# A change to a kernel

A Trainium2 kernel in raw Bass. Each change is traced through the code before it is run; then its result is given, and at the end why.

## The inputs

From the reference program:

~~~python
D_MODEL = 1024
BATCH = 1
SEQ = 512
DEPTH = 1
CHUNK = 64
N_MEM = 256
HEAD_DIM = 64
FOX_HEADS = 8
CHUNK_HEADS = 8
FOX_WIDTH = FOX_HEADS * HEAD_DIM
CHUNK_WIDTH = CHUNK_HEADS * HEAD_DIM
IN_COLS = 3 * FOX_WIDTH + FOX_HEADS + 3 * CHUNK_WIDTH
Q_BLOCK = 128
LEFT_CHUNKS = 8
REL_CLIP = 128
NUM_REL = CHUNK + REL_CLIP
MEM_HEADS = 4
MEM_HEAD_DIM = D_MODEL // MEM_HEADS
D_FF = -(-8 * D_MODEL // 768) * 256
EPS = 1e-6
NEG_INF = -1e30
N_MIXERS = 3
ATTN_GROUPS = ((128, 1), (512, 4), (2048, 16))
ATTN_N_GROUPS = len(ATTN_GROUPS)
ATTN_HEADS_PER_GROUP = 8
ATTN_HEAD_DIM = 64
ATTN_BLOCK = 128
ATTN_GROUP_WIDTH = ATTN_HEADS_PER_GROUP * ATTN_HEAD_DIM
ATTN_IN_WIDTH = ATTN_N_GROUPS * 3 * ATTN_GROUP_WIDTH
CONV_CHANNELS = D_MODEL
CONV_WIDTH = 31
HGRN_EXPAND = 128
HGRN_HEADS = D_MODEL // HGRN_EXPAND
HGRN_KEY_DIM = HGRN_HEADS * HGRN_EXPAND
HGRN_HEAD_V = D_MODEL // HGRN_HEADS
HGRN_VALUE_DIM = HGRN_HEADS * HGRN_HEAD_V
HGRN_CHUNK = 64
FFN_HIDDEN = 2816
def setup_inputs(seed=0):
    out = dict(first_inputs(seed))
    for name, value in second_inputs(seed + 1).items():
        if name != "x":
            out[name + "_2"] = value
    return out
def setup_inputs(seed=0):
    import zlib
    import numpy as np
    out = dict(_drawn_inputs(seed))
    spreads = {}
    factors = {'mixer_norm_2': 8.0,
     'ffn_norm_2': 6.859,
     'attn_q_gain_2': 8.0,
     'attn_k_gain_2': 8.0,
     'ffn_conv_b_2': 7.098}
    for name, (base, spread) in spreads.items():
        noise = np.random.default_rng([zlib.crc32(name.encode()), seed]).standard_normal(out[name].shape)
        drawn = base * np.exp(spread * noise) if base else spread * noise
        out[name] = __import__('jax').numpy.asarray(drawn.astype(out[name].dtype))
    for name, factor in factors.items():
        out[name] = (out[name] * factor).astype(out[name].dtype)
    return out
~~~

## The kernel

This version passes the check below. Parts that the changes do not touch are left out, as marked.

~~~python
import concourse.bass as bass
from concourse import mybir
from contextlib import ExitStack
S = 512
D = 1024
KT = D // 128
N_MEM = 256
HEADS = 8
HW = 512
N_REL = 192
D_FF = 2816
FT = D_FF // 128
IN_COLS = 3080
EPS = 1e-6
NEG = -1e30
CHUNK = 2048
CREDIT = 4
# ... lines 18 to 47 left out
        self.before = i * (per * gemm.signals) + (gemm.signal0 + o * gemm.signals)
# ... lines 49 to 51 left out
        self.last = self.last_of_gemm and gemm.name == GEMMS[-1][0]
def over_chunks(eng, gemm, body):
# ... lines 54 to 56 left out
    turns = gemm.chunks // 2 - odd
# ... lines 58 to 64 left out
def two_blocks_kernel(nc, A, out):
    F, R = mybir.dt.float32, mybir.dt.float32r
    ALU, ACT, AX = mybir.AluOpType, mybir.ActivationFunctionType, mybir.AxisListType
    ds = bass.ds
# ... lines 69 to 91 left out
    with ctx:
        def sb(name, shape, dt=F):
            return ctx.enter_context(nc.sbuf_tensor(name, shape, dt))
        def sem(name):
            return ctx.enter_context(nc.semaphore(name))
        raw = sb("raw", [128, 2, CHUNK])
        w_hi = sb("w_hi", [128, 2, CHUNK], R)
        w_lo = sb("w_lo", [128, 2, CHUNK], R)
        a_hi = sb("a_hi", [128, KT, S], R)
        a_lo = sb("a_lo", [128, KT, S], R)
        x_t = sb("x_t", [128, KT, S])
# ... lines 103 to 111 stand in the diff
        rstd = sb("rstd", [128, S])
        vec = sb("vec", [128, 3 * 128])
        gate_bias = sb("gate_bias", [8, 1])
        eps = sb("eps", [128, 1])
        row_sq = sb("row_sq", [128, 8])
        row_std = sb("row_std", [128, 8])
        row_rstd = sb("row_rstd", [128, 8])
        neg_max = sb("neg_max", [128, 4])
        row_sum = sb("row_sum", [128, 4])
        row_recip = sb("row_recip", [128, 4])
        mod4 = sb("mod4", [128, 4])
        ps = ctx.enter_context(nc.psum_tensor("ps", [128, 8, 512], F))
        rel_dram = nc.dram_tensor("rel_dram", [HEADS, 640], F, kind="Internal").ap()
        def region(start, *shape):
            n = 1
            for d in shape:
                n *= d
            ap = arena[:, start:start + n]
            if len(shape) == 2:
                ap = ap.rearrange("p (a b) -> p a b", b=shape[1])
            return ap
        def flat(start, n):
            return arena[:, ds(start, n)]
        def pair_of_hidden(c):
            return flat(c * (2 * S), 2 * S).rearrange("p (a n) -> p a n", a=2)
        QK_1, V_1, REL, HEADS_1, Y_1, MEM_K, MEM_V, MEM_Q, V_2 = (
            0, 8192, 12288, 16384, 0, 8192, 10240, 0, 12288)
        qk_1 = region(0, 16, S)
# ... lines 140 to 145 stand in the diff
        y_1 = region(0, KT, S)
        mem_tok = region(4096, 2, D)
        mem_t = region(6144, KT, N_MEM)
        mem_k = region(8192, KT, N_MEM)
        mem_v = region(10240, 2, D)
        mem_q = region(0, KT, S)
        mem_q_pad = region(12288, 4, S)
        hidden = region(0, FT, S)
        y_ffn = region(12288, KT, S)
        gate_act = region(16384, 2, S)
        conv = region(17408, 4, S)
        qk_2 = region(0, 24, S)
        v_2 = region(12288, 12, HW)
# ... lines 159 to 170 stand in the diff
        x_flat = x_t[:, :, :].rearrange("p k n -> p (k n)")
        raw_loaded = [sem("raw_loaded_0"), sem("raw_loaded_1")]
        weights_hi = sem("weights_hi")
        weights_split = sem("weights_split")
        tile_done = sem("tile_done")
        freed = {"act": sem("freed_by_act"), "dve": sem("freed_by_dve")}
        x_loaded, mem_loaded, vec_loaded = sem("x_loaded"), sem("mem_loaded"), sem("vec_loaded")
        rel_loaded, rel_stored, rel_spread = sem("rel_loaded"), sem("rel_stored"), sem("rel_spread")
        out_stored = [sem("out_stored_0"), sem("out_stored_1")]
        const_step, const_ready, mask_step, mask_ready = (
# ... lines 181 to 187 stand in the diff
        q_padded = sem("q_padded")
        pad_cleared = sem("pad_cleared")
        row_step, heads_scaled = sem("row_step"), sem("heads_scaled")
        silu_done = sem("silu_done")
        hidden_written, hidden_hi, hidden_split = sem("hidden_written"), sem("hidden_hi"), sem("hidden_split")
        conv_base, conv_tap = sem("conv_base"), sem("conv_tap")
        dil_sq, dil_mean, dil_std, dil_rstd, dil_written = (
            sem(n) for n in ("dil_sq", "dil_mean", "dil_std", "dil_rstd", "dil_written"))
        x_block2, x_final = sem("x_block2"), sem("x_final")
        freed_down = sem("freed_down")
        out_turned, out_copied = sem("out_turned"), sem("out_copied")
        class Norm:
            def __init__(self, n):
                self.sq, self.mean, self.std, self.rstd, self.value, self.hi, self.ready = (
                    sem(f"{n}_{s}") for s in ("sq", "mean", "std", "rstd", "value", "hi", "ready"))
        norms = {n: Norm(n) for n in ("mix_pre", "mix_post", "mem_kv_pre", "mem_pre", "mem_post",
                                      "ffn_pre", "ffn_post", "mixer_2", "ffn_2")}
        class Turn:
            def __init__(self, n):
                self.turned, self.hi, self.read = sem(f"{n}_turned"), sem(f"{n}_hi"), sem(f"{n}_read")
        turns = {n: Turn(n) for n in ("x", "mem", "mix", "memo", "dil")}
# ... lines 209 to 213 left out
        class Units:
# ... lines 215 to 218 left out
            def last(self, p):
                return isinstance(p, int) and p == self.pairs - 1
            def padded(self, p, half):
                return p * (2 * self.pads) + (self.pads0 + (half + 1) * self.pads)
            def keys(self, u):
                return (u % 4 + 1) * 128
            def scores(self, u):
                return ps[:, 4 + u % 2, 0:self.keys(u)]
            def turned(self, u):
# ... lines 228 to 247 left out
        class Heads64(Units):
            def __init__(self, base, pads0, pads, q, v, out):
                super().__init__(base, pads0, pads, 4, 64)
                self.q, self.v, self.to = q, v, out
            def pad(self, dve, p, half):
                rows = slice(64 * half, 64 * half + 64)
# ... lines 254 to 270 stand in the diff
                return flat(p * 128 + (HEADS_1 + u % 4 * D + self.to + u // 4 * 64), 64)
        class MemoryHeads(Units):
            def keys(self, u):
                return N_MEM
            def pad(self, dve, p, half):
                dve.tensor_scalar(mem_q_pad[:, 2 * half:2 * half + 2, :],
                                  flat(p * (4 * S) + (MEM_Q + half * 2 * S), 2 * S).rearrange("p (a n) -> p a n", a=2),
                                  0.0625, None, ALU.mult).then_inc(q_padded, 1)
            def score(self, pe, p, u):
                half, i = u // 4, u % 4
                for k in range(2):
                    last = pe.matmul(self.scores(u), mem_q_pad[:, 2 * half + k, i * 128:(i + 1) * 128],
# ... lines 283 to 289 left out
        class DilatedHeads(Units):
            def keys(self, u):
                return 768
            def scores(self, u):
                b = 4 * (1 - u % 2)
                return ps[:, b:b + 2, :].rearrange("p b n -> p (b n)")[:, 0:768]
            def turned(self, u):
# ... lines 297 to 299 left out
            def pad(self, dve, p, half):
                rows = slice(64 * half, 64 * half + 64)
                for g in range(3):
                    dve.tensor_scalar(q_pad_2[rows, 3 * half + g, :], arena[rows, ds(p * S + 8 * g * S, S)], 0.125, None,
                                      ALU.mult).then_inc(q_padded, 1)
# ... lines 305 to 317 stand in the diff
            def out(self, p, u):
                return flat(p * S + (u % 4 * 128 + u // 4 * 64), 64)
        FOX = Heads64(CREDIT, 0, 2, 0, 0, 0)
        CHUNKED = Heads64(CREDIT + 32, 16, 1, 8, 4, HW)
        MEMORY = MemoryHeads(CREDIT + 64, 24, 1, 2, 256)
        DILATED = DilatedHeads(CREDIT + 80, 28, 3, 4, 64)
        block = ctx.enter_context(nc.Block())
        @block.sync
        def _(sp):
            def load_chunk(ch):
                sp.wait_ge(weights_split, ch.g + (CREDIT - 1))
# ... lines 329 to 340 left out
            for b in range(4):
                sp.dma_start(x_tok[:, b, :], A["x"][0, b * 128:(b + 1) * 128, :]).then_inc(x_loaded, 16)
            for name, *_ in GEMMS:
                over_chunks(sp, G[name], load_chunk)
            for b in range(4):
                sp.wait_ge(out_copied, b + 1)
                sp.dma_start(out[0, b * 128:(b + 1) * 128, :], out_tok[:, b % 2, :]).then_inc(out_stored[b % 2], 16)
            for b in range(2):
                sp.wait_ge(out_stored[b], 32)
# ... lines 350 to 383 stand in the diff
            def load_vectors():
                def rows(name, v):
                    n, at = v.shape[0] // 128, VEC[name]
                    act.dma_start(vec_rows[at % 128:at % 128 + n, at // 128, :],
                                  v.rearrange("(a n) -> a n", n=128)).then_inc(vec_loaded, 16)
                act.wait_ge(vec_cleared, 1)
                for name, key in (("mix_pre", "g_mix_pre"), ("mix_post", "g_mix_post"), ("mem_pre", "g_mem_pre"),
# ... lines 391 to 393 left out
                    rows(name, A[key][0])
                for tap in range(3):
                    rows(f"tap{tap}", A["ffn_conv_w_2"][0, tap])
                for name, key in (("q_gain", "attn_q_gain_2"), ("k_gain", "attn_k_gain_2")):
                    for half in range(2):
# ... lines 399 to 407 stand in the diff
                act.wait_ge(raw_loaded[ch.next_slot], ch.next_loads)
                if not ch.first:
                    act.wait_ge(tile_done, ch.before)
                act.activation(w_hi[:, ch.next_slot, :], raw[:, ch.next_slot, :], ACT.Copy).then_inc(weights_hi, 1)
# ... lines 412 to 418 left out
            def std_of(norm, tokens=S):
                act.wait_ge(norm.mean, KT)
                act.activation(std[:, 0:tokens], ps[:, 4, 0:tokens], ACT.Sqrt, bias=eps[:, :]).then_inc(norm.std, 1)
            def operand_hi(norm, tokens=S):
                for k in range(KT):
                    act.wait_ge(norm.value, k + 1)
                    act.activation(a_hi[:, k, 0:tokens], normed[:, k % 2, 0:tokens], ACT.Copy).then_inc(norm.hi, 1)
            def turned_hi(turn, tiles, gain, columns):
                for f in range(tiles):
                    act.wait_ge(turn.turned, f + 1)
                    act.activation(columns(a_hi, f), ps[:, 4 + f % 4, :].rearrange("p (r j) -> p r j", r=4),
                                   ACT.Identity, scale=1.0 if gain is None else gain(f)).then_inc(turn.hi, 1)
# ... lines 431 to 437 left out
            def feature_tiles(dst, first=0, tokens=S):
                return lambda ch, j, src: act.activation(
                    arena[:, ds(ch.c * (2 * tokens) + (dst + (first + j) * tokens), tokens)], src[:, 0:tokens], ACT.Copy)
            def token_tiles(dst, first):
                return lambda ch, j, src: act.activation(
                    dst[:, first + 2 * j:first + 2 * j + 2, ds(ch.c * 256, 256)],
                    src.rearrange("p (b n) -> p b n", b=2), ACT.Copy)
# ... lines 445 to 450 stand in the diff
                               accum_out=row_sum[:, u % 4:u % 4 + 1]).then_inc(probs_done, 1)
            def attention(units):
                units.pipeline(act, lead=lambda p, u: exps(units, p, u))
            act.sem_inc(freed["act"], CREDIT)
            act.sem_inc(probs_done, CREDIT)
            load_vectors()
            squares_of(norms["mix_pre"], x_t, ready=(turns["x"].read, 1))
            std_of(norms["mix_pre"])
            act.wait_ge(raw_loaded[0], 32)
            act.activation(w_hi[:, 0, :], raw[:, 0, :], ACT.Copy).then_inc(weights_hi, 1)
            operand_hi(norms["mix_pre"])
            z, e, u_ = probs[0:8, 0, 0:S], probs[0:8, 1, 0:S], probs_t[0:8, 0, 0:S]
# ... lines 463 to 468 stand in the diff
            act.wait_ge(gate_step, 1)
# ... lines 470 to 475 stand in the diff
            tiles_out("chunk_v", token_tiles(v_1, 4))
            attention(FOX)
            attention(CHUNKED)
            squares_of(norms["mem_kv_pre"], mem_t, N_MEM, ready=(turns["mem"].read, 1))
            std_of(norms["mem_kv_pre"], N_MEM)
            act.wait_ge(heads_done, CREDIT + 64)
            for b in range(4):
                for half in range(2):
# ... lines 484 to 486 left out
                    act.activation(squares[:, n % 2, :], heads_1[:, b, half * HW:(half + 1) * HW], ACT.Square,
                                   accum_out=row_sq[:, n:n + 1]).then_inc(row_step, 1)
            act.wait_ge(row_step, 8)
            act.activation(row_std[:, :], row_sq[:, :], ACT.Sqrt, scale=1.0 / HW, bias=eps[:, :]).then_inc(row_step, 1)
# ... lines 491 to 493 left out
            for k in range(KT):
                act.wait_ge(norms["mem_kv_pre"].value, k + 1)
                act.activation(a_hi[:, k, 0:N_MEM], mem_t[:, k, :], ACT.Copy).then_inc(norms["mem_kv_pre"].hi, 1)
# ... lines 497 to 513 left out
            def gate(ch):
                split_hi(ch)
                act.wait_ge(tile_done, ch.before + 1)
                act.wait_ge(hidden_written, ch.c + (CREDIT - 1))
                act.activation(gate_act[:, ch.o, :], ps[:, 2 * ch.o, :], ACT.Silu).then_inc(silu_done, 1)
            def rows_hi(ch):
                if not ch.last:
                    split_hi(ch)
                if not ch.last_of_gemm:
                    to = 2 * ((ch.o + 1) % 2)
                    act.activation(a_hi[:, to:to + 2, :], pair_of_hidden(ch.c + 1), ACT.Copy).then_inc(hidden_hi, 1)
            def first_rows_hi(gemm, written):
# ... lines 526 to 534 stand in the diff
            squares_of(norms["ffn_post"], y_ffn, ready=(freed_down, 1))
            std_of(norms["ffn_post"])
            squares_of(norms["mixer_2"], x_t, ready=(norms["ffn_post"].ready, 1))
            std_of(norms["mixer_2"])
            operand_hi(norms["mixer_2"])
            with act.Fori(0, 3) as grp:
                for c in range(6):
                    ch = Chunk(G["dil_in"], grp, 6, c)
                    split_hi(ch)
                    if c < 4:
                        for j in range(2):
                            t, n = 2 * c + j, 8 * grp + (2 * c + j)
                            act.wait_ge(tile_done, ch.before + (j + 1))
                            act.wait_ge(dil_mean, n - 1 + CREDIT)
                            act.activation(squares[:, t % 2, :], ps[:, t % 4, :], ACT.Square).then_inc(dil_sq, 1)
                            act.wait_ge(dil_mean, n + 1 + CREDIT)
                            act.wait_ge(dil_rstd, n + CREDIT)
                            act.activation(std[:, :], ps[:, 4 + t % 2, :], ACT.Sqrt, bias=eps[:, :]).then_inc(dil_std, 1)
# ... lines 553 to 561 left out
            def conv_gate(ch):
                split_hi(ch)
                for j in range(2):
                    act.wait_ge(tile_done, ch.before + (j + 1))
                    act.wait_ge(hidden_written, ch.c + (2 * CREDIT + FT - 1))
                    act.activation(conv[:, 2 * ch.o + j, :], ps[:, (ch.o * 2 + j) % 4, :], ACT.Identity,
                                   bias=vcol("conv_b", ch.c + j * FT), scale=vcol("tap2", ch.c + j * FT))\
# ... lines 569 to 575 left out
        def _(dve):
# ... lines 577 to 584 left out
            def operand(name, src, used, permute=False):
# ... lines 586 to 598 left out
                for k in range(KT):
# ... lines 600 to 602 left out
                    dve.tensor_tensor(a_lo[:, k, :], normed[:, k % 2, :], a_hi[:, k, :].bitcast(F),
                                      ALU.subtract).then_inc(norm.ready, 1)
            def residual(name, y):
                norm = norms[name]
                def value(k):
                    dve.scalar_tensor_tensor(out=y[:, k, :], in0=y[:, k, :], scalar=vcol(name, k), in1=rstd[:, :],
                                             op0=ALU.mult, op1=ALU.mult).then_inc(norm.value, 1)
                value(0)
                for k in range(KT):
# ... lines 612 to 614 left out
                    dve.tensor_tensor(x_t[:, k, :], x_t[:, k, :], y[:, k, :], ALU.add).then_inc(norm.ready, 1)
            def turned_lo(turn, tiles, gain, columns):
                for f in range(tiles):
# ... lines 618 to 620 left out
                    if gain is None:
                        dve.tensor_tensor(columns(a_lo, f), src, hi, ALU.subtract).then_inc(turn.read, 1)
                    else:
                        dve.scalar_tensor_tensor(out=columns(a_lo, f), in0=src, scalar=gain(f), in1=hi,
                                                 op0=ALU.mult, op1=ALU.subtract).then_inc(turn.read, 1)
            def splits(name):
                over_chunks(dve, G[name], split_lo)
            def pad(units, p, half):
                units.pad(dve, p, half)
            def lead(units):
                def f(p, u):
# ... lines 632 to 637 stand in the diff
                        pad(units, p + 1, u // 4)
                return f
            def turned_out(units):
                def f(p, u):
                    n = units.number(p, u)
                    dve.wait_ge(turned, n + 1)
                    dve.wait_ge(values_done, n - 1)
                    dve.tensor_copy(probs_t[:, u % 2, 0:units.keys(u)], units.turned(u)).then_inc(turned_read, 1)
                return f
            def heads_out(units):
                def f(p, u):
                    n = units.number(p, u)
                    dve.wait_ge(probs_done, n + 1)
                    dve.reciprocal(row_recip[:, u % 4:u % 4 + 1], row_sum[:, u % 4:u % 4 + 1]).then_inc(recip_done, 1)
                    dve.wait_ge(recip_done, n + 1)
                    dve.wait_ge(values_done, n + 1)
                    dve.tensor_scalar(units.out(p, u), ps[:, 2 + u % 2, 0:units.width], row_recip[:, u % 4:u % 4 + 1],
                                      None, ALU.mult).then_inc(heads_done, 1)
# ... lines 656 to 661 left out
            dve.memset(eps[:, :], EPS).then_inc(const_ready, 1)
# ... lines 663 to 670 left out
            for s in (max_done, turned_read, recip_done, heads_done):
                dve.sem_inc(s, CREDIT)
            for f in range(KT):
                dve.wait_ge(turns["x"].turned, f + 1)
                dve.tensor_copy(x_t[:, f, :], ps[:, 4 + f % 4, :]).then_inc(turns["x"].read, 1)
# ... lines 676 to 686 left out
            dve.wait_ge(gate_step, 2)
            dve.tensor_scalar(u_, e, 1.0, None, ALU.add).then_inc(gate_step, 1)
            dve.wait_ge(gate_step, 4)
            dve.tensor_scalar(r, u_, -1.0, None, ALU.add).then_inc(gate_step, 1)
            dve.wait_ge(gate_step, 5)
            dve.tensor_tensor(r, e, r, ALU.subtract).then_inc(gate_step, 1)
            dve.reciprocal(w, u_).then_inc(gate_step, 1)
            dve.wait_ge(gate_step, 7)
            dve.tensor_tensor(r, r, w, ALU.mult).then_inc(gate_step, 1)
            dve.wait_ge(gate_step, 8)
            dve.tensor_tensor(r, r, ln, ALU.add).then_inc(gate_step, 1)
            dve.wait_ge(gate_step, 9)
# ... lines 699 to 714 stand in the diff
            attention(FOX)
            attention(CHUNKED)
            for f in range(KT):
                dve.wait_ge(turns["mem"].turned, f + 1)
                dve.tensor_copy(mem_t[:, f, :], ps[:, 4 + f % 4, 0:N_MEM]).then_inc(turns["mem"].read, 1)
            rstd_of(norms["mem_kv_pre"], N_MEM)
            for k in range(KT):
                dve.scalar_tensor_tensor(out=mem_t[:, k, :], in0=mem_t[:, k, :], scalar=vcol("mem_kv_pre", k),
                                         in1=rstd[:, 0:N_MEM], op0=ALU.mult, op1=ALU.mult)\
# ... lines 724 to 727 left out
            for b in range(4):
                for half in range(2):
                    n = 2 * b + half
                    part = heads_1[:, b, half * HW:(half + 1) * HW]
                    dve.tensor_scalar(part, part, row_rstd[:, n:n + 1], None, ALU.mult).then_inc(heads_scaled, 1)
# ... lines 733 to 736 left out
            for k in range(KT):
                dve.wait_ge(norms["mem_kv_pre"].hi, k + 1)
                dve.tensor_tensor(a_lo[:, k, 0:N_MEM], mem_t[:, k, :], a_hi[:, k, 0:N_MEM].bitcast(F),
                                  ALU.subtract).then_inc(norms["mem_kv_pre"].ready, 1)
            rstd_of(norms["mix_post"])
# ... lines 742 to 747 stand in the diff
            dve.wait_ge(freed["act"], CREDIT + G["mem_q"].freed_end)
            attention(MEMORY)
            turned_lo(turns["memo"], KT, None, straight)
            splits("mem_o")
            rstd_of(norms["mem_post"])
# ... lines 753 to 755 left out
            def gated(ch):
# ... lines 757 to 759 left out
                dve.tensor_tensor(arena[:, ds(ch.c * S, S)], gate_act[:, ch.o, :],
                                  ps[:, 2 * ch.o + 1, :], ALU.mult).then_inc(hidden_written, 1)
                dve.wait_ge(hidden_written, ch.c + (CREDIT + 1))
                dve.sem_inc(freed["dve"], 2)
            def rows_lo(ch, base):
                if not ch.last:
                    split_lo(ch)
                if not ch.last_of_gemm:
                    to = 2 * ((ch.o + 1) % 2)
                    dve.wait_ge(hidden_hi, ch.c + (base + 2))
                    dve.tensor_tensor(a_lo[:, to:to + 2, :], pair_of_hidden(ch.c + 1),
                                      a_hi[:, to:to + 2, :].bitcast(F), ALU.subtract).then_inc(hidden_split, 1)
            def first_rows_lo(base):
                dve.wait_ge(hidden_hi, base + 1)
                dve.tensor_tensor(a_lo[:, 0:2, :], hidden[:, 0:2, :], a_hi[:, 0:2, :].bitcast(F),
                                  ALU.subtract).then_inc(hidden_split, 1)
            over_chunks(dve, G["ffn_up"], gated)
            first_rows_lo(0)
# ... lines 778 to 792 stand in the diff
                for c in range(6):
                    ch = Chunk(G["dil_in"], grp, 6, c)
                    split_lo(ch)
                    for j in range(2):
                        if c < 4:
                            t, n = 2 * c + j, 8 * grp + (2 * c + j)
                            dve.wait_ge(dil_std, n + 1)
                            dve.wait_ge(freed["dve"], ch.freed + (j + CREDIT))
                            dve.reciprocal(rstd[:, :], std[:, :]).then_inc(dil_rstd, 1)
                            dve.wait_ge(dil_rstd, n + 1 + CREDIT)
                            dve.scalar_tensor_tensor(
                                out=arena[:, ds(n * S, S)], in0=ps[:, t % 4, :],
                                scalar=vcol("q_gain" if c < 2 else "k_gain", grp), in1=rstd[:, :],
                                op0=ALU.mult, op1=ALU.mult).then_inc(freed["dve"], 1)
# ... lines 807 to 812 left out
            dve.wait_ge(freed["dve"], CREDIT + G["dil_in"].freed_end)
# ... lines 814 to 860 left out
        def _(pe):
# ... lines 862 to 873 left out
            def feature_major(name, previous, tokens=S, tiles=2, k_tiles=KT):
                enter(name, previous)
                by = G[name].freed_by
                def body(ch):
                    chunk_ready(ch)
                    whi, wlo = weights(ch.slot, k_tiles)
                    for j in range(tiles):
# ... lines 881 to 883 left out
                        for k in range(k_tiles):
                            last = three(ps[:, bank, 0:tokens], (whi[:, k, cols], wlo[:, k, cols]),
# ... lines 886 to 888 left out
            def token_chunk(ch, by, bank0, blocks):
                chunk_ready(ch)
                whi, wlo = weights(ch.slot, KT)
                for j in range(2):
                    pe.wait_ge(freed[by], ch.freed + (j + 1))
                    for h in range(blocks):
                        b = blocks * j + h
                        tok = slice(b * 128, b * 128 + 128)
                        for k in range(KT):
                            last = three(ps[:, (bank0 + j) % 4, h * 256:h * 256 + 256],
# ... lines 899 to 904 left out
            def down(name, previous, base):
                enter(name, previous)
                def body(ch):
# ... lines 908 to 910 left out
                    for k in range(2):
                        for j in range(8):
                            cols = slice(j * 128, j * 128 + 128)
                            at = 2 * (ch.o % 2) + k
                            last = three(ps[:, j, :], (whi[:, k, cols], wlo[:, k, cols]),
# ... lines 916 to 924 left out
            def turn(t, tiles, src, blocks=4):
                for f in range(tiles):
                    if f >= 4:
                        pe.wait_ge(t.read, f - 3)
                    for b in range(blocks):
                        last = pe.transpose(ps[:, 4 + f % 4, b * 128:(b + 1) * 128], src(f, b), ident[:, :])
# ... lines 931 to 939 left out
            def turn_probs(units):
                def f(p, u):
# ... lines 942 to 944 left out
                    for b in range(units.keys(u) // 128):
                        last = pe.transpose(units.turned(u)[:, b * 128:(b + 1) * 128],
# ... lines 947 to 949 left out
            def values(units):
                def f(p, u):
# ... lines 952 to 955 left out
                    for b in range(blocks):
                        last = pe.matmul(ps[:, 2 + u % 2, 0:units.width], probs_t[:, u % 2, b * 128:(b + 1) * 128],
# ... lines 958 to 962 left out
            for s in (scores_done, turned, values_done, dil_mean):
                pe.sem_inc(s, CREDIT)
            pe.wait_ge(const_ready, 6)
            for f in range(KT):
                if f >= 4:
                    pe.wait_ge(turns["x"].read, f - 3)
                for b in range(4):
                    if f == 0:
                        pe.wait_ge(x_loaded, 64)
                    last = pe.transpose(ps[:, 4 + f % 4, b * 128:(b + 1) * 128], x_tok[:, b, f * 128:(f + 1) * 128],
                                        ident[:, :])
                last.then_inc(turns["x"].turned, 1)
            pe.wait_ge(vec_loaded, 20 * 16)
            for t in range(3):
                pe.transpose(ps[:, 0, t * 128:(t + 1) * 128], vec_rows[:, t, :], ident[:, :]).then_inc(vec_turned, 1)
            pe.wait_ge(turns["x"].read, KT)
# ... lines 979 to 984 left out
            for k in range(KT):
                last = three(ps[:, 0, :], (whi[:, k, 0:128], wlo[:, k, 0:128]), (a_hi[:, k, :], a_lo[:, k, :]),
                             k == 0, k == KT - 1)
            last.then_inc(tile_done, 1)
            feature_major("fox_qk", "forget")
            token_major("fox_v", "fox_qk")
# ... lines 991 to 999 stand in the diff
            pe.wait_ge(turns["mem"].read, KT)
            means(norms["mem_kv_pre"], N_MEM)
            pe.wait_ge(norms["mem_kv_pre"].std, 1)
            pe.wait_ge(heads_scaled, 8)
            turn(turns["mix"], KT, lambda f, b: heads_1[:, b, f * 128:(f + 1) * 128])
            pe.wait_ge(turns["mix"].read, KT)
# ... lines 1006 to 1016 left out
            pe.wait_ge(heads_done, CREDIT + 80)
            turn(turns["memo"], KT, lambda f, b: heads_1[:, b, f * 128:(f + 1) * 128])
            pe.wait_ge(turns["memo"].read, KT)
# ... lines 1020 to 1035 left out
            with pe.Fori(0, 3) as grp:
                for c in range(6):
# ... lines 1038 to 1043 left out
                    for j in range(2):
# ... lines 1045 to 1047 left out
                        for k in range(KT):
                            last = three(ps[:, t % 4, :], (whi[:, k, cols], wlo[:, k, cols]),
                                         (a_hi[:, k, :], a_lo[:, k, :]), k == 0, k == KT - 1)
                        last.then_inc(tile_done, 1)
                        if t >= 1:
                            head_mean(8 * grp + (t - 1), t - 1)
# ... lines 1054 to 1060 stand in the diff
            pe.wait_ge(turns["dil"].read, 4)
            feature_major("dil_out", "dil_in", tiles=4, k_tiles=4)
            means(norms["ffn_2"])
            pe.wait_ge(norms["ffn_2"].ready, KT)
            feature_major("conv_up", "dil_out")
            down("conv_down", "conv_up", 11)
            for b in range(4):
# ... lines 1068 to 1071 left out
                for f in range(KT):
                    last = pe.transpose(ps[:, 2 * (b % 2) + f // 4, (f % 4) * 128:(f % 4 + 1) * 128],
                                        x_t[:, f, b * 128:(b + 1) * 128], ident[:, :])
                last.then_inc(out_turned, 1)
# ... lines 1076 to 1094 left out
~~~

## The check

Each version is built for the chip and then run in the instruction-level simulator with its race detector on. The run must end, and the outputs must be finite and agree with the reference within bounds. A version can fail by a data race, a semaphore race, a deadlock, NaN or inf, wrong values, a read of memory that it has not written, or a refusal by the build. The simulator fills memory that was never written with NaN and refuses most reads of bytes that still belong to an earlier tile. The race detector takes semaphore waits and drains, with what follows from them, as order. Queue order serves between TensorE's matmuls and transposes, except in the row-tile case below; on another engine it does not order a compute instruction's write after an earlier compute instruction's read, whatever the distance. It also counts as data races, when nothing orders them, two engines on one PSUM bank and 32-partition quadrant, reads included; two matmuls from different row tiles of one tiling mode into one bank and quadrant; and two Pool instructions in which different Q7 cores both read or both write the same 16 partitions, the cores being counted from each operand's start partition. A wait on an engine's compute instruction covers its earlier compute instructions. Most reads of SBUF or PSUM bytes last written under another tensor's name are refused, padding included.

## Change 1, to the kernel above

~~~diff
--- before.py
+++ after.py
@@ -103,9 +103,10 @@
         arena = sb("arena", [128, 21504])
         probs = sb("probs", [128, 2, 768])
         probs_t = sb("probs_t", [128, 2, 768])
-        consts = sb("consts", [128, 1920])
+        masks = sb("masks", [128, 1152], R)
         ident = sb("ident", [128, 128])
-        flip = sb("flip", [128, 128])
+        ident_r = sb("ident_r", [128, 128], R)
+        sel_col = sb("sel_col", [128, HEADS])
         mean_d = sb("mean_d", [128, 128])
         mean_head = sb("mean_head", [128, 128])
         std = sb("std", [128, S])
@@ -140,6 +141,9 @@
         v_1 = region(8192, 8, HW)
         rel = region(12288, HEADS, S)
         rel_rows = arena[0:HEADS, 12288:12288 + 640]
+        rel_back = region(16384, HEADS, S)
+        rel_pad = region(0, 2, S)
+        causal_made = region(20864, 128)
         heads_1 = region(16384, 4, D)
         q_pad_1 = region(20480, 2, S)
         x_tok = region(16384, 4, D)
@@ -159,12 +163,14 @@
         q_pad_2 = region(18432, 6, S)
         heads_2 = region(0, 4, S)
         out_tok = region(12288, 2, D)
-        causal = consts[:, 0:128]
-        minus_sel = consts[:, 128:1152].rearrange("p (h n) -> p h n", h=HEADS)
-        decay = consts[:, 1152:1664]
-        sel_pad = consts[:, 1664:1920].rearrange("p (a n) -> p a n", a=2)
-        band = consts[:, 0:896]
-        stride_masks = consts[:, 896:1152]
+        decay = masks[:, 0:512]
+        causal = masks[:, 512:640]
+        sel_pad = masks[:, 640:896].rearrange("p (a n) -> p a n", a=2)
+        decay_made = probs[0:8, 0, 0:S]
+        band = masks[:, 0:896]
+        stride_masks = masks[:, 896:1152]
+        masks_made = region(14336, 1152)
+        band_made, stride_made = masks_made[:, 0:896], masks_made[:, 896:1152]
         squares = probs[:, :, 0:S]
         normed = probs_t[:, :, 0:S]
         vec_rows = region(20480, 3, 128)
@@ -181,7 +187,7 @@
             sem("const_step"), sem("const_ready"), sem("mask_step"), sem("mask_ready"))
         vec_cleared, vec_turned, vec_ready = sem("vec_cleared"), sem("vec_turned"), sem("vec_ready")
         gate_step, decay_ready = sem("gate_step"), sem("decay_ready")
-        rel_row, rel_ready = sem("rel_row"), sem("rel_ready")
+        rel_row, rel_ready, rel_padded = sem("rel_row"), sem("rel_ready"), sem("rel_padded")
         scores_done, max_done, probs_done, turned, turned_read, values_done, recip_done, heads_done = (
             sem(n) for n in ("scores_done", "max_done", "probs_done", "turned", "turned_read",
                              "values_done", "recip_done", "heads_done"))
@@ -254,17 +260,18 @@
                 dve.tensor_scalar(q_pad_1[rows, half, :], arena[rows, ds(p * S + (QK_1 + self.q * S), S)], 0.125, None,
                                   ALU.mult).then_inc(q_padded, 1)
                 if self.pads == 2:
-                    dve.tensor_copy(sel_pad[:, half, :], consts[:, ds(p * 256 + (128 + half * 128), 128)])\
+                    dve.tensor_copy(sel_pad[:, half, :], sel_col[:, ds(p * 2 + half, 1)].to_broadcast([128, 128]))\
                        .then_inc(q_padded, 1)
             def score(self, pe, p, u):
                 half, i, n = u // 4, u % 4, self.keys(u)
-                pe.matmul(self.scores(u), q_pad_1[:, half, i * 128:(i + 1) * 128],
-                          flat(p * S + (QK_1 + (self.q + 4) * S), n), start=True, stop=False)
-                if self.pads == 2:
-                    pe.matmul(self.scores(u), sel_pad[:, half, :], decay[:, 0:n], start=False, stop=False)
-                    return pe.matmul(self.scores(u)[:, n - 128:n], ident[:, :], causal, start=False, stop=True)
-                return pe.matmul(self.scores(u), flip[:, :], flat(p * (2 * S) + (REL + half * S + (3 - i) * 128), n),
-                                 start=False, stop=True)
+                last = pe.matmul(self.scores(u), q_pad_1[:, half, i * 128:(i + 1) * 128],
+                          flat(p * S + (QK_1 + (self.q + 4) * S), n), start=True, stop=self.pads == 1)
+                if self.pads == 1:
+                    return last
+                pe.matmul(self.scores(u), sel_pad[:, half, :], decay[:, 0:n], start=False, stop=False)
+                return pe.matmul(self.scores(u)[:, n - 128:n], ident_r[:, :], causal, start=False, stop=True)
+            def bias(self, u):
+                return rel_pad[:, u // 4, (3 - u % 4) * 128:S]
             def value(self, p, u, b):
                 return flat(p * 128 + (V_1 + (self.v + b) * HW + u // 4 * 64), 64)
             def out(self, p, u):
@@ -305,13 +312,13 @@
             def score(self, pe, p, u):
                 half, r = u // 4, u % 4
                 out, own = self.scores(u), slice(r * 128, (r + 1) * 128)
-                pe.matmul(out[:, S:768], ident[:, :], stride_masks, start=True, stop=False)
+                pe.matmul(out[:, S:768], ident_r[:, :], stride_masks, start=True, stop=False)
                 for g in (1, 2):
                     at = S + (g - 1) * 128
                     pe.matmul(out[:, at:at + 128], q_pad_2[:, 3 * half + g, own],
                               flat(p * S + ((8 * g + 4) * S + r * 128), 128), start=False, stop=g == 2)
                 pe.matmul(out[:, 0:S], q_pad_2[:, 3 * half, own], flat(p * S + 4 * S, S), start=True, stop=False)
-                return pe.matmul(out[:, 0:S], ident[:, :], band[:, (3 - r) * 128:(7 - r) * 128], start=False, stop=True)
+                return pe.matmul(out[:, 0:S], ident_r[:, :], band[:, (3 - r) * 128:(7 - r) * 128], start=False, stop=True)
             def value(self, p, u, b):
                 tile = b if b < 4 else 4 * (b - 3) + u % 4
                 return flat(p * 128 + (V_2 + tile * HW + u // 4 * 64), 64)
@@ -350,34 +357,48 @@
         @block.gpsimd
         def _(pool):
             pool.memset(ident[:, :], 0.0).then_inc(const_step, 1)
-            pool.memset(causal, 0.0).then_inc(const_step, 1)
-            pool.memset(minus_sel, 0.0).then_inc(const_step, 1)
+            pool.memset(causal_made, 0.0).then_inc(const_step, 1)
+            pool.memset(sel_col[:, :], 0.0).then_inc(const_step, 1)
             pool.memset(mean_d[:, :], 1.0 / D).then_inc(const_ready, 1)
-            pool.memset(flip[:, :], 0.0).then_inc(const_step, 1)
-            pool.wait_ge(const_step, 4)
-            pool.affine_select(out=flip[:, :], in_=flip[:, :], compare_op=ALU.not_equal, fill=1.0,
-                               base=-127, pattern=[[1, 128]], channel_multiplier=1).then_inc(const_ready, 1)
+            pool.memset(decay.bitcast(F), 0.0).then_inc(const_ready, 1)
+            pool.wait_ge(const_step, 3)
             pool.affine_select(out=ident[:, :], in_=ident[:, :], compare_op=ALU.not_equal, fill=1.0,
                                base=0, pattern=[[-1, 128]], channel_multiplier=1).then_inc(const_ready, 1)
-            pool.affine_select(out=causal, in_=causal, compare_op=ALU.is_ge, fill=NEG,
+            pool.affine_select(out=causal_made, in_=causal_made, compare_op=ALU.is_ge, fill=NEG,
                                base=0, pattern=[[-1, 128]], channel_multiplier=1).then_inc(const_ready, 1)
-            pool.affine_select(out=minus_sel, in_=minus_sel, compare_op=ALU.not_equal, fill=-1.0,
-                               base=0, pattern=[[-1, HEADS], [0, 128]], channel_multiplier=1).then_inc(const_ready, 1)
+            pool.affine_select(out=sel_col[:, :], in_=sel_col[:, :], compare_op=ALU.not_equal, fill=-1.0,
+                               base=0, pattern=[[-1, HEADS]], channel_multiplier=1).then_inc(const_step, 1)
+            pool.wait_ge(const_step, 4)
+            pool.affine_select(out=sel_col[:, :], in_=sel_col[:, :], compare_op=ALU.not_equal, fill=-1.0,
+                               base=-32, pattern=[[-1, HEADS]], channel_multiplier=1).then_inc(const_ready, 1)
             pool.wait_ge(rel_row, 2)
             pool.dma_start(rel_dram, rel_rows).then_inc(rel_stored, 16)
             pool.wait_ge(rel_stored, 16)
-            pool.dma_start(rel, bass.AP(rel_dram.tensor, 0, [[1, 128], [640, HEADS], [1, S]])).then_inc(rel_spread, 16)
+            pool.wait_ge(turns["x"].read, KT)
+            pool.dma_start(rel_back, bass.AP(rel_dram.tensor, 0, [[1, 128], [640, HEADS], [1, S]]))\
+                .then_inc(rel_spread, 16)
+            pool.wait_ge(rel_spread, 16)
+            pool.tensor_copy(rel, rel_back[:, :, ::-1]).then_inc(rel_row, 1)
+            pool.wait_ge(rel_row, 3)
+            pool.memset(rel[0:64, :, S - 64:S], NEG).then_inc(rel_ready, 1)
+            pool.wait_ge(rel_ready, 1)
+            pool.wait_ge(scores_done, CREDIT + 32)
+            with pool.Fori(0, HEADS // 2) as p:
+                for half in range(2):
+                    pool.wait_ge(max_done, p * 8 + (CHUNKED.base + 4 * half - 4))
+                    pool.tensor_copy(rel_pad[:, half, :], flat(p * (2 * S) + (REL + half * S), S))\
+                        .then_inc(rel_padded, 1)
             pool.wait_ge(scores_done, CREDIT + 64)
             pool.dma_start(mem_tok, A["mem"][0].rearrange("(b p) n -> p b n", p=128)).then_inc(mem_loaded, 16)
-            pool.memset(band, 0.0).then_inc(mask_step, 1)
-            pool.memset(stride_masks, 0.0).then_inc(mask_step, 1)
+            pool.wait_ge(max_done, CREDIT + 64)
+            pool.memset(masks_made, 0.0).then_inc(mask_step, 1)
+            pool.wait_ge(mask_step, 1)
+            pool.affine_select(out=band_made, in_=band_made, compare_op=ALU.is_ge, fill=NEG, base=3,
+                               pattern=[[-1, 7], [-4, 128]], channel_multiplier=4).then_inc(mask_step, 1)
             pool.wait_ge(mask_step, 2)
-            pool.affine_select(out=band, in_=band, compare_op=ALU.is_ge, fill=NEG, base=3,
-                               pattern=[[-1, 7], [-4, 128]], channel_multiplier=4).then_inc(mask_step, 1)
-            pool.wait_ge(mask_step, 3)
-            pool.affine_select(out=band, in_=band, compare_op=ALU.is_ge, fill=NEG, base=125,
+            pool.affine_select(out=band_made, in_=band_made, compare_op=ALU.is_ge, fill=NEG, base=125,
                                pattern=[[1, 7], [4, 128]], channel_multiplier=-4).then_inc(mask_ready, 1)
-            pool.affine_select(out=stride_masks, in_=stride_masks, compare_op=ALU.is_ge, fill=NEG, base=0,
+            pool.affine_select(out=stride_made, in_=stride_made, compare_op=ALU.is_ge, fill=NEG, base=0,
                                pattern=[[0, 2], [-1, 128]], channel_multiplier=1).then_inc(mask_ready, 1)
         @block.scalar
         def _(act):
@@ -399,9 +420,7 @@
                         at = VEC[name]
                         act.dma_start(vec_rows[at % 128:at % 128 + 3, at // 128, half * 64:half * 64 + 64],
                                       A[key][0]).then_inc(vec_loaded, 16)
-                act.dma_start(rel_rows[:, 383:575], bass.AP(A["rel_bias"].tensor, N_REL - 1, [[N_REL, HEADS], [-1, N_REL]]),
-                              allow_slow_non_contiguous=True)\
-                   .then_inc(rel_loaded, 16)
+                act.dma_start(rel_rows[:, 64:256], A["rel_bias"][0]).then_inc(rel_loaded, 16)
                 act.dma_start(gate_bias[:, :], A["b_fgate"][0].rearrange("(h a) -> h a", a=1),
                               allow_slow_non_contiguous=True).then_inc(vec_loaded, 16)
             def split_hi(ch):
@@ -445,6 +464,12 @@
             def exps(units, p, u):
                 n, U = units.number(p, u), units.keys(u)
                 act.wait_ge(max_done, n + 1)
+                if units is CHUNKED:
+                    act.wait_ge(recip_done, n - 3)
+                    act.activation(probs[:, u % 2, 0:U], probs[:, u % 2, 0:U], ACT.Exp, scale=-1.0,
+                                   bias=neg_max[:, u % 4:u % 4 + 1],
+                                   accum_out=row_sum[:, u % 4:u % 4 + 1]).then_inc(probs_done, 1)
+                    return
                 act.wait_ge(turned, n - 1)
                 act.wait_ge(recip_done, n - 3)
                 act.activation(probs[:, u % 2, 0:U], units.scores(u), ACT.Exp, bias=neg_max[:, u % 4:u % 4 + 1],
@@ -463,6 +488,9 @@
             first = Chunk(G["forget"], 0, 2, 0)
             split_hi(first)
             act.wait_ge(tile_done, 1)
+            act.wait_ge(const_ready, 6)
+            act.activation(ident_r[:, :], ident[:, :], ACT.Copy).then_inc(decay_ready, 1)
+            act.activation(causal, causal_made, ACT.Copy).then_inc(decay_ready, 1)
             act.activation(z, ps[0:8, 0, :], ACT.Identity, bias=gate_bias[:, :]).then_inc(freed["act"], 1)
             act.wait_ge(freed["act"], CREDIT + 1)
             act.activation(e, z, ACT.Abs).then_inc(gate_step, 1)
@@ -470,6 +498,8 @@
             act.activation(e, e, ACT.Exp, scale=-1.0).then_inc(gate_step, 1)
             act.wait_ge(gate_step, 3)
             act.activation(probs_t[0:8, 1, 0:S], u_, ACT.Ln).then_inc(gate_step, 1)
+            act.wait_ge(gate_step, 12)
+            act.activation(decay[0:8, :], decay_made, ACT.Copy).then_inc(decay_ready, 1)
             tiles_out("fox_qk", feature_tiles(QK_1))
             tiles_out("fox_v", token_tiles(v_1, 0))
             tiles_out("chunk_qk", feature_tiles(QK_1, 8))
@@ -526,9 +556,12 @@
                 act.wait_ge(hidden_written, written)
                 act.wait_ge(tile_done, gemm.signal0)
                 act.activation(a_hi[:, 0:2, :], hidden[:, 0:2, :], ACT.Copy).then_inc(hidden_hi, 1)
+            act.wait_ge(mask_ready, 8)
+            act.activation(masks[:, :], masks_made, ACT.Copy).then_inc(mask_ready, 1)
             over_chunks(act, G["ffn_up"], gate)
             first_rows_hi(G["ffn_down"], CREDIT + FT)
             over_chunks(act, G["ffn_down"], rows_hi)
+            act.wait_ge(mask_ready, 9)
             act.wait_ge(tile_done, G["ffn_down"].signal_end)
             for k in range(KT):
                 act.activation(y_ffn[:, k, :], ps[:, k, :], ACT.Copy).then_inc(freed_down, 1)
@@ -632,6 +665,17 @@
                     n = units.number(p, u)
                     dve.wait_ge(scores_done, n + 1)
                     dve.wait_ge(probs_done, n - 3)
+                    if units is CHUNKED:
+                        dve.wait_ge(turned, n - 1)
+                        if u % 4 == 0:
+                            dve.wait_ge(rel_padded, p * 2 + (u // 4 + 1))
+                        dve.tensor_tensor_reduce(out=probs[:, u % 2, 0:units.keys(u)], in0=units.scores(u),
+                                                 in1=units.bias(u), scale=-1.0, scalar=3e38, op0=ALU.add,
+                                                 op1=ALU.min, accum_out=neg_max[:, u % 4:u % 4 + 1])\
+                           .then_inc(max_done, 1)
+                        if u in (3, 7) and not units.last(p):
+                            pad(units, p + 1, u // 4)
+                        return
                     dve.tensor_reduce(neg_max[:, u % 4:u % 4 + 1], units.scores(u), axis=AX.X, op=ALU.max,
                                       negate=True).then_inc(max_done, 1)
                     if u in (3, 7) and not units.last(p):
@@ -699,16 +743,16 @@
             dve.scalar_tensor_tensor(out=r, in0=z, scalar=0.0, in1=r, op0=ALU.min, op1=ALU.subtract)\
                .then_inc(gate_step, 1)
             dve.memset(w, 1.0).then_inc(gate_step, 1)
-            dve.memset(decay, 0.0).then_inc(gate_step, 1)
-            dve.wait_ge(gate_step, 12)
-            dve.tensor_tensor_scan(decay[0:8, :], w, r, 0.0, ALU.mult, ALU.add).then_inc(decay_ready, 1)
+            dve.wait_ge(gate_step, 11)
+            dve.tensor_tensor_scan(decay_made, w, r, 0.0, ALU.mult, ALU.add).then_inc(gate_step, 1)
+            dve.wait_ge(decay_ready, 3)
+            dve.tensor_tensor(decay[32:40, :], decay_made, decay[0:8, :].bitcast(F), ALU.subtract)\
+               .then_inc(decay_ready, 1)
             dve.wait_ge(rel_loaded, 16)
-            dve.tensor_copy(rel_rows[:, 0:383], rel_rows[:, 383:384].to_broadcast([HEADS, 383])).then_inc(rel_row, 1)
-            dve.tensor_copy(rel_rows[:, 575:640], rel_rows[:, 574:575].to_broadcast([HEADS, 65])).then_inc(rel_row, 1)
+            dve.tensor_copy(rel_rows[:, 0:64], rel_rows[:, 64:65].to_broadcast([HEADS, 64])).then_inc(rel_row, 1)
+            dve.tensor_copy(rel_rows[:, 256:640], rel_rows[:, 255:256].to_broadcast([HEADS, 384])).then_inc(rel_row, 1)
             for name in ("fox_qk", "fox_v", "chunk_qk", "chunk_v"):
                 splits(name)
-            dve.wait_ge(rel_spread, 16)
-            dve.memset(rel[64:128, :, S - 64:S], NEG).then_inc(rel_ready, 1)
             dve.memset(q_pad_1, 0.0).then_inc(pad_cleared, 1)
             dve.wait_ge(pad_cleared, 4)
             dve.wait_ge(freed["act"], CREDIT + G["chunk_v"].freed_end)
@@ -742,6 +786,15 @@
             residual("mix_post", y_1)
             splits("mem_k")
             splits("mem_v")
+            dve.wait_ge(mask_ready, 2)
+            dve.tensor_reduce(mod4[:, :], ident[:, :].rearrange("p (a b) -> p b a", b=4), axis=AX.X, op=ALU.add)\
+               .then_inc(mask_ready, 1)
+            dve.wait_ge(mask_ready, 3)
+            dve.tensor_scalar(mod4[:, :], mod4[:, :], -1.0, -NEG, ALU.add, ALU.mult).then_inc(mask_ready, 1)
+            dve.wait_ge(mask_ready, 4)
+            for b in range(4):
+                part = stride_made[:, 128:256].rearrange("p (a b) -> p b a", b=4)[:, b, :]
+                dve.tensor_scalar(part, part, mod4[:, b:b + 1], None, ALU.add).then_inc(mask_ready, 1)
             rstd_of(norms["mem_pre"])
             operand("mem_pre", x_t, G["mem_v"].signal_end)
             splits("mem_q")
@@ -778,15 +831,6 @@
             over_chunks(dve, G["ffn_down"], lambda ch: rows_lo(ch, 0))
             rstd_of(norms["ffn_post"])
             residual("ffn_post", y_ffn)
-            dve.wait_ge(mask_ready, 2)
-            dve.tensor_reduce(mod4[:, :], ident[:, :].rearrange("p (a b) -> p b a", b=4), axis=AX.X, op=ALU.add)\
-               .then_inc(mask_ready, 1)
-            dve.wait_ge(mask_ready, 3)
-            dve.tensor_scalar(mod4[:, :], mod4[:, :], -1.0, -NEG, ALU.add, ALU.mult).then_inc(mask_ready, 1)
-            dve.wait_ge(mask_ready, 4)
-            for b in range(4):
-                part = stride_masks[:, 128:256].rearrange("p (a b) -> p b a", b=4)[:, b, :]
-                dve.tensor_scalar(part, part, mod4[:, b:b + 1], None, ALU.add).then_inc(mask_ready, 1)
             rstd_of(norms["mixer_2"])
             operand("mixer_2", x_t, G["ffn_down"].signal_end, permute=True)
             with dve.Fori(0, 3) as grp:
@@ -991,9 +1035,8 @@
             feature_major("chunk_qk", "fox_v")
             token_major("chunk_v", "chunk_qk")
             enter("", "chunk_v")
-            pe.wait_ge(decay_ready, 1)
+            pe.wait_ge(decay_ready, 4)
             attention(FOX)
-            pe.wait_ge(rel_ready, 1)
             attention(CHUNKED)
             pe.wait_ge(mem_loaded, 16)
             turn(turns["mem"], KT, lambda f, b: mem_tok[:, b, f * 128:(f + 1) * 128], 2)
@@ -1054,7 +1097,7 @@
                     if c == 3:
                         head_mean(8 * grp + 7, 7)
             enter("", "dil_in")
-            pe.wait_ge(mask_ready, 8)
+            pe.wait_ge(mask_ready, 9)
             attention(DILATED)
             pe.wait_ge(heads_done, CREDIT + 112)
             turn(turns["dil"], 4, lambda f, b: heads_2[:, f, b * 128:(b + 1) * 128])
~~~

### Trace

1. Hunks in order.
- Allocation: `consts` and `flip` go; `masks` [128,1152] R, `ident_r` [128,128] R, `sel_col` [128,8] F come.
- Arena views: `rel_back` 16384..20479, `rel_pad` 0..1023, `causal_made` 20864..20991.
- Views of `masks`: `decay` 0:512, `causal` 512:640, `sel_pad` 640:896, `band` 0:896, `stride_masks` 896:1152; `decay_made` in `probs[0:8,0]`; `masks_made` arena 14336..15487.
- New semaphore `rel_padded`.
- `Heads64`: `sel_pad` filled from `sel_col`; CHUNKED keeps one matmul; new `bias(u)` in `rel_pad`.
- `DilatedHeads.score`: `ident_r` replaces `ident`.
- Pool: new constants, `memset(decay.bitcast(F))`, DMA into `rel_back`, reversed copy, `rel_pad` loop, masks built in `masks_made`.
- ACT: forward `rel_bias` load; in-place Exp for CHUNKED; copies into `ident_r`, `causal`, `decay[0:8]`, `masks`; waits `mask_ready` 8 and 9.
- DVE: `tensor_tensor_reduce` for CHUNKED; scan into `decay_made`; low part into `decay[32:40]`; new row padding; `rel` memset removed; mod4 block moved earlier.
- PE: `decay_ready` 4, `rel_ready` wait removed, `mask_ready` 9.

2. Space. Removed 1920+128 words per partition, added 1152+128+8. SBUF use shrinks.

3. Writers of float32r operands. The FOX matmul `pe.matmul(self.scores(u), sel_pad[:, half, :], decay[:, 0:n], ...)` now reads `decay` as R on all 128 partitions. Its writers before FOX: ACT Copy into `decay[0:8, :]` (R output), DVE `tensor_tensor` into `decay[32:40, :]` (R output), and `pool.memset(decay.bitcast(F), 0.0)`, an F write. Rows 8..31 and 40..127 have only that F writer before FOX. Every R operand of the passing code whose writes are printed (`w_hi`, `a_hi`, `a_lo`) is written with an R output, and `bitcast(F)` appears there only on reads. Does the build accept an F-typed producer for an R matmul operand? The Trainium skill does not say. The value 0.0 is exact, so numbers are unaffected. This stays an open build risk, as does the removed `dve.memset(decay, 0.0)` having moved to Pool.

4. Start partitions. `dve.tensor_tensor(decay[32:40, :], decay_made, decay[0:8, :].bitcast(F), ALU.subtract)`: both SBUF inputs start at partition 0, so the compiler check that the Trainium skill, "VectorE: DVE Perf Modes", describes for differing input starts is met. Output starts at 32 and the operand fits one quadrant. `tensor_tensor_reduce` has one PSUM input (`scores`) and one SBUF input, which is allowed.

5. Constant counts. `const_step`: three memsets give 3, the first `sel_col` select gives 4, and `pool.wait_ge(const_step, 4)` orders the second. `const_ready`: `mean_d`, `decay` memset, `ident`, `causal_made`, second `sel_col` select, plus DVE `eps` = 6, as before. ACT's `wait_ge(const_ready, 6)` covers `ident`, `causal_made` and the `decay` memset. `sel_col[p,h]` = -1 at p=h and p=32+h, which picks minus (high + low).

6. `causal_made` against `vec_rows`. `vec_rows` spans 20480..20863; `causal_made` starts at 20864: disjoint. `q_pad_1` (20480..21503) covers it later. `dve.memset(q_pad_1, 0.0)` follows `dve.wait_ge(decay_ready, 3)`, which needs all three ACT increments, the `causal` copy among them. Ordered.

7. `decay_made` aliases `z` (`probs[0:8, 0, 0:S]`). `gate_step` before the scan: Abs, Exp, add, Ln (4), five DVE steps (9), the `z` read and `memset(w)` (11). `dve.wait_ge(gate_step, 11)` covers the last `z` read; the scan gives 12, ACT waits 12. The DVE subtract makes `decay_ready` 4; PE waits 4 before FOX, and FOX Exp writes into `probs` follow from those scores. No gap.

8. `rel_back` over `x_tok` and `heads_1`. `pool.wait_ge(turns["x"].read, KT)` follows the transposes that read `x_tok`. The reversed copy `pool.tensor_copy(rel, rel_back[:, :, ::-1])` reads 16384..20479. FOX then writes `heads_1` there: `units.out(p, u)` = `p*128 + HEADS_1 + u%4*D + u//4*64`, for p=0, u=0 words 16384..16447. What orders this DVE write after the Pool read? The copy increments `rel_row` to 3, waited only by Pool. The next signal, `rel_ready`, is also waited only by Pool, since `pe.wait_ge(rel_ready, 1)` and `dve.wait_ge(rel_spread, 16)` are removed. DVE first learns of this Pool progress at `wait_ge(rel_padded, ...)` inside CHUNKED, after all of FOX. The FOX chain waits on `const_ready` 6, which Pool signals before the DMA, and on `decay_ready`, `scores_done`, `probs_done`, `values_done`, none from Pool. So the DMA write of `rel_back` and the Pool read of it are both unordered against the FOX `heads_out` writes. This is a data race on arena 16384 onward. Lines 632 to 637, 656 to 661 and 699 to 714 matter here; the diff prints the last range with no Pool wait, and 656 to 661 are left out, unchanged, and predate `rel_back`.

9. `rel_pad` over `qk_1` tiles 0 and 1, the FOX queries. DVE `pad` reads `arena[rows, p*S ...]` for p=0,1. Pool waits `scores_done` 36 and `max_done` `36+0-4` = 32 at p=0, half=0. FOX scores of pair 3 wait on `q_padded`, and a wait on DVE covers its earlier pads. Ordered. CHUNKED reads tiles 8..15, clear of 0..1023.

10. `rel_pad` reuse. `max_done` reaches n+1 after unit n, with CHUNKED units 36..67. p=1, half=0 waits 8+32 = 40, covering units 36..39, the readers of half 0. p=1, half=1 waits 44, covering 40..43. p=3, half=1 waits 60, covering 56..59. DVE waits `rel_padded` 1, 2, up to 8 at p=3, u=4. Pool's waits depend only on earlier units, so no cycle forms.

11. CHUNKED arithmetic. `probs` = -(s+b), accumulator min = -max, Exp with scale -1 and bias -max gives exp(s+b-max). The `turned, n - 1` wait moves to DVE, the new first writer of the slot. `rel[p,h,j]` = row[p+511-j]; the slice from `(3-i)*128` gives index (query-key)+127, and the table sits at offset 64, so entry = distance+63, spanning 0..191. The masked corner `rel[0:64, :, S-64:S]` hides the next chunk from the first 64 queries. Consistent.

12. `masks_made` at 14336..15487 lies inside `rel` and inside `y_ffn`. `pool.wait_ge(max_done, CREDIT + 64)` and Pool's own loop: the last copies were waited by DVE through `rel_padded` 8 before `max_done` 68, so the memset is ordered. `mem_q_pad` ends at 14335, `hidden` at 11263. `mask_ready`: 2+1+1+4 = 8, ACT copy 9; `act.wait_ge(mask_ready, 9)` precedes the `y_ffn` writes. The DVE increments followed FOX and CHUNKED, so PE reads of `masks` are complete before the overwrite. No fault arises here.

13. Weighing. The open question of step 3 would act at build time, but no printed line or rule shows a refusal. The race of step 8 is structural: no semaphore path links the `rel_back` DMA or its Pool read to the first FOX head write, on any schedule, and the detector ignores distance. All other new accesses close. The forecast is a data race on arena word 16384 onward during FOX, with a build refusal as the second candidate.

Verdict before the run: it fails with a data race (chance of passing: 8 in 100).

### Result

The version failed with a data race.

~~~text
RaceCondition: Single-core race (core 0)
WRITE(arena) without proper synchronization with prior op READ(arena) which is Pool instruction #17, but this WRITE is only synchronized with Pool instructions through #14.
Prior Instruction I-609 :  PL TensorCopy wait:S[rel_spread]>=16 out=[dt.float32@arena_set+12288:[[21504, 128], [1, 4096]]] in=[dt.float32@arena_set+16895:[[21504, 128], [512, 8], [-1, 512]]]  update:S[rel_row]++1
Current Instruction I-2570 : DVE TensorScalarPtr out=[dt.float32@arena_set:R[DVE_tmp_2568][[21504, 128], [1, 64]]] in=[dt.float32@ps_set+1024:[[4096, 128], [1, 64]], dt.float32@row_recip_set:[[4, 128], [1, 1]]] op0=AluOpType.mult reverse0=False op1=AluOpType.bypass reverse1=False apply_transpose=False is_tensor_scalar_addr=False is_scalar_tensor_tensor=False is_tensor_tensor_scan=False negate_second_output=False  update:S[heads_done]++1
~~~

## Trying a fix

Step 8 found this race. Prior I-609 is the Pool copy reading `rel_back`; current I-2570 is a DVE `heads_out` write increasing `heads_done`. DVE knows Pool only through #14, not #17. `rel_ready` 1 follows that copy, so DVE must wait for it before FOX.

~~~diff
--- before.py
+++ after.py
@@ -754,4 +754,5 @@
             for name in ("fox_qk", "fox_v", "chunk_qk", "chunk_v"):
                 splits(name)
+            dve.wait_ge(rel_ready, 1)
             dve.memset(q_pad_1, 0.0).then_inc(pad_cleared, 1)
             dve.wait_ge(pad_cleared, 4)
~~~

The wait puts every FOX head write after the reversed copy, and through Pool's own waits after the DMA into `rel_back`. Pool needs only `rel_row` 2 and `turns["x"].read`, both raised earlier by DVE, so no cycle forms, and no count or space changes. What remains is a hidden fault: CHUNKED's new `turned` wait on DVE rests on a left-out pipeline order, and its `tensor_tensor_reduce` values and the mask copy have not yet been reached. These keep the odds moderate. Chance of passing: 66 in 100.

The patched version passed the check.

The run confirms that the wait orders the FOX head writes after Pool's reversed copy and that no second fault was hidden; the patched version was not run on a chip. It cures the fault and keeps the whole change. It gives up the overlap of Pool's staging with the `q_pad_1` clearing, which shares no words with `rel_back`, and with early FOX work. Directly before `attention(FOX)`, or in `heads_out`, would also do.

## Why change 1 failed

The rule comes from the check: a write over bytes that another engine read earlier must be ordered after that read by semaphore waits or drains, with what follows from them. Before the change the DMA went straight into `rel`, and Pool read nothing in `heads_1`.

The Trainium skill, "Trainium Architecture — The Big Picture", states that engines synchronise only through semaphores and that unsynchronised access is a real hazard. On a chip a late copy would put head outputs into the bias; only timing prevents it (not run).

The trace in hindsight. Step 8 decided it, and it holds: it named the Pool read of `rel_back`, the FOX head write and the missing semaphore path.

The doubt in step 3 is settled for the build: the version built and ran with `pool.memset(decay.bitcast(F), 0.0)`. The other race in step 8, the DMA into `rel_back` against the head writes, is not named by the message. The patched version closes it too, since `rel_ready` also follows `pool.wait_ge(rel_spread, 16)`.

Steps 5 and 8 assumed no further increments or waits in left-out lines. Steps 9, 10 and 12 took the unit numbering from the unprinted `number` method.

To carry over. When a change adds a staging region that aliases a buffer another engine fills later, check that a wait, direct or through other engines, orders that engine's first write after the last read of the staging region and after the write that filled it. Also list every cross-engine wait that the change removes or turns into a same-engine wait.
